# A change to a kernel

A Trainium2 kernel in raw Bass. Each change is traced through the code before it is run; then its result is given, and at the end why.

## The inputs

From the reference program:

~~~python
D_MODEL = 1024
BATCH = 1
SEQ = 256
DEPTH = 4
N_MIXERS = 3
N_META = 16
BLOCK_Q = 128
RMS_EPS = 1e-6
SB_HEADS = 8
SB_HEAD_DIM = D_MODEL // SB_HEADS
SB_SCALE = 1.0 / math.sqrt(SB_HEAD_DIM)
MLA_HEADS = 8
MLA_NOPE_DIM = 128
MLA_ROPE_DIM = 64
MLA_V_DIM = 128
MLA_Q_RANK = 3 * D_MODEL // 8
MLA_KV_RANK = D_MODEL // 4
MLA_SCALE = 1.0 / math.sqrt(MLA_NOPE_DIM + MLA_ROPE_DIM)
ROPE_THETA = 10000.0
RW_HEAD_DIM = 64
RW_HEADS = D_MODEL // RW_HEAD_DIM
RW_DECAY_LORA = 64
RW_A_LORA = 64
RW_GATE_LORA = 160
RW_LN_EPS = 64e-5
D_FF = ((8 * D_MODEL // 3 + 127) // 128) * 128
N_SB = (DEPTH + 2) // 3
N_MLA = (DEPTH + 1) // 3
N_RWKV = DEPTH // 3
kernel_name = 'hybrid_sb_mla_rwkv7_macaron'
_drawn_inputs = setup_inputs
def setup_inputs(seed: int = 0) -> dict:
    key = jax.random.key(seed)
    counter = [0]
    def nxt():
        counter[0] += 1
        return jax.random.fold_in(key, counter[0])
    def nrm(shape, scale):
        return jax.random.normal(nxt(), shape, jnp.float32) * scale
    def gain(shape):
        return 1.0 + nrm(shape, 0.05)
    d = D_MODEL
    mla_in_w = MLA_Q_RANK + MLA_KV_RANK + MLA_ROPE_DIM
    return {
        'x': nrm((BATCH, SEQ, d), 1.0),
        'meta_tokens': nrm((N_META, d), 1.0),
        'norm_gains': gain((DEPTH, 3, 2, d)),
        'ffn_w_in': nrm((DEPTH, 2, d, 2 * D_FF), d ** -0.5),
        'ffn_w_out': nrm((DEPTH, 2, D_FF, d), D_FF ** -0.5),
        'sb_w_in': nrm((N_SB, d, 3 * SB_HEADS * SB_HEAD_DIM), d ** -0.5),
        'sb_w_out': nrm((N_SB, SB_HEADS * SB_HEAD_DIM, d), (SB_HEADS * SB_HEAD_DIM) ** -0.5),
        'mla_w_in': nrm((N_MLA, d, mla_in_w), d ** -0.5),
        'mla_q_norm': gain((N_MLA, MLA_Q_RANK)),
        'mla_kv_norm': gain((N_MLA, MLA_KV_RANK)),
        'mla_w_uq': nrm((N_MLA, MLA_Q_RANK, MLA_HEADS * (MLA_NOPE_DIM + MLA_ROPE_DIM)), MLA_Q_RANK ** -0.5),
        'mla_w_ukv': nrm((N_MLA, MLA_KV_RANK, MLA_HEADS * (MLA_NOPE_DIM + MLA_V_DIM)), MLA_KV_RANK ** -0.5),
        'mla_w_out': nrm((N_MLA, MLA_HEADS * MLA_V_DIM, d), (MLA_HEADS * MLA_V_DIM) ** -0.5),
        'rw_mix': jax.random.uniform(nxt(), (N_RWKV, 6, d), jnp.float32),
        'rw_w_in': nrm((N_RWKV, 3, d, d), d ** -0.5),
        'rw_w0': jax.random.uniform(nxt(), (N_RWKV, d), jnp.float32, -6.0, -1.0),
        'rw_w1': nrm((N_RWKV, d, RW_DECAY_LORA), d ** -0.5),
        'rw_w2': nrm((N_RWKV, RW_DECAY_LORA, d), 0.3 * RW_DECAY_LORA ** -0.5),
        'rw_a0': nrm((N_RWKV, d), 0.1),
        'rw_a1': nrm((N_RWKV, d, RW_A_LORA), d ** -0.5),
        'rw_a2': nrm((N_RWKV, RW_A_LORA, d), 0.3 * RW_A_LORA ** -0.5),
        'rw_g1': nrm((N_RWKV, d, RW_GATE_LORA), d ** -0.5),
        'rw_g2': nrm((N_RWKV, RW_GATE_LORA, d), RW_GATE_LORA ** -0.5),
        'rw_k_k': 0.85 + nrm((N_RWKV, d), 0.05),
        'rw_k_a': gain((N_RWKV, d)),
        'rw_r_k': nrm((N_RWKV, RW_HEADS, RW_HEAD_DIM), 0.1),
        'rw_ln_w': gain((N_RWKV, d)),
        'rw_ln_b': nrm((N_RWKV, d), 0.01),
        'rw_w_out': nrm((N_RWKV, d, d), d ** -0.5),
    }
def setup_inputs(seed=0):
    import zlib
    import numpy as np
    out = dict(_drawn_inputs(seed))
    spreads = {}
    factors = {'rw_w1': 4.462, 'rw_w2': 4.647, 'rw_a0': 2.753, 'rw_ln_b': 8.0}
    for name, (base, spread) in spreads.items():
        noise = np.random.default_rng([zlib.crc32(name.encode()), seed]).standard_normal(out[name].shape)
        drawn = base * np.exp(spread * noise) if base else spread * noise
        out[name] = __import__('jax').numpy.asarray(drawn.astype(out[name].dtype))
    for name, factor in factors.items():
        out[name] = (out[name] * factor).astype(out[name].dtype)
    return out
~~~

## The kernel

This version passes the check below. Parts that the changes do not touch are left out, as marked.

~~~python
from contextlib import ExitStack
import numpy as np
import concourse.bass as bass
from concourse import mybir
from concourse.alu_op_type import AluOpType as ALU
ACT = mybir.ActivationFunctionType
AX = mybir.AxisListType
F32, F32R, BF16 = mybir.dt.float32, mybir.dt.float32r, mybir.dt.bfloat16
P = 128
D = 1024
DT_ = D // P
META, SEQ = 16, 256
L = META + SEQ
# ... lines 14 to 26 left out
NCH, LEVELS = 5, 6
PAIRS = 4
NEG = -1e30
TC = 64
LP = 320
# ... lines 32 to 38 left out
        self.name, self.start, self.units, self.blocks, self.array, self.first = name, start, units, blocks, array, first
        self.iters = units // RING
        self.name_key = (name, start)
def sections(plan):
    out, at, seen = [], 0, {}
    for name, units, blocks, array in plan:
        out.append(Section(name, at, units, blocks, array, seen.get(array, 0)))
        seen[array] = seen.get(array, 0) + units
        at += units
# ... lines 48 to 63 left out
class Steps:
    def __init__(self, eng, sem):
        self.eng, self.sem, self.n = eng, sem, 0
    def link(self, ins):
        ins.then_inc(self.sem, 1)
        self.n += 1
        self.eng.wait_ge(self.sem, self.n)
def build(nc, A, out, layers):
    secs = sections(plan_of(layers))
    ctx = ExitStack()
    with ctx:
        sb = lambda name, shape, dt=F32: ctx.enter_context(nc.sbuf_tensor(name, shape, dt))
        sem = lambda name: ctx.enter_context(nc.semaphore(name))
# ... lines 77 to 80 left out
        pend, pad1 = sb("pend", [P, DT_, NCH - 1]), sb("pad1", [P, 1])
# ... lines 82 to 86 left out
        bc = lambda cols, width: cols.unsqueeze(2).broadcast_to([P, cols.shape[1], width])
# ... lines 88 to 96 left out
        bank = [ctx.enter_context(nc.psum_tensor(f"bank{b}", [P, 512], F32)) for b in range(8)]
# ... lines 98 to 100 left out
        with ExitStack() as place:
            ps = lambda name, shape, dt=F32: place.enter_context(nc.sbuf_tensor(name, shape, dt))
            hid_hi, hid_lo = ps("hid_hi", [P, FT, L], F32R), ps("hid_lo", [P, FT, L], F32R)
            gs, up, sg, hid = (ps(n, [P, 2, L]) for n in ("gs", "up", "sg", "hid"))
        with ExitStack() as place:
            ps = lambda name, shape, dt=F32: place.enter_context(nc.sbuf_tensor(name, shape, dt))
# ... lines 107 to 109 left out
        with ExitStack() as place:
            ps = lambda name, shape, dt=F32: place.enter_context(nc.sbuf_tensor(name, shape, dt))
# ... lines 112 to 125 left out
        with ExitStack() as place:
            ps = lambda name, shape, dt=F32: place.enter_context(nc.sbuf_tensor(name, shape, dt))
            before = ps("before", [P, 4 * DT_ * L])
            r_, k_, w_, a_, v_ = (ps(n, [P, DT_, LP]) for n in ("r_", "k_", "w_", "a_", "v_"))
            g_ = ps("g_", [P, DT_, L])
        with ExitStack() as place:
            ps = lambda name, shape, dt=F32: place.enter_context(nc.sbuf_tensor(name, shape, dt))
            xx, lt = ps("xx", [P, DT_, L]), ps("lt", [P, 4, L])
            lr_hi, lr_lo = ps("lr_hi", [P, 4, L], F32R), ps("lr_lo", [P, 4, L], F32R)
        with ExitStack() as place:
            ps = lambda name, shape, dt=F32: place.enter_context(nc.sbuf_tensor(name, shape, dt))
            cs, ex, ex2, ex3 = (ps(n, [P, DT_, L]) for n in ("cs", "ex", "ex2", "ex3"))
        xplace.close()
        with ExitStack() as place:
            ps = lambda name, shape, dt=F32: place.enter_context(nc.sbuf_tensor(name, shape, dt))
            yl, aml = ps("yl", [P, DT_, LP]), ps("aml", [P, DT_, LP])
            spare = ps("spare", [P, 2 * CAP * 2 * P - 2 * DT_ * LP])
            tb, tk, u_ = ps("tb", [P, DT_, LP]), ps("tk", [P, DT_, LP]), ps("u_", [P, DT_, 64])
            tv, am, rb, rk = (ps(n, [P, DT_, LP]) for n in ("tv", "am", "rb", "rk"))
            ysq, ystd, yrs = (ps(n, [P, 2, L]) for n in ("ysq", "ystd", "yrs"))
        tinv, inv, akv, sa, states = a_, k_, v_, am, a_
        edge = lambda s, k: raw[:, s, DT_ * P + TC * k:DT_ * P + TC * k + TC]
        m_lower, m_upper, m_upper_eq = (edge(0, k) for k in range(3))
        m_level = [edge((3 + k) // 6, (3 + k) % 6) for k in range(LEVELS)]
        ident64, centre64 = edge(1, 3), edge(1, 4)
        pick = lambda k: raw[:, 1, DT_ * P + 5 * TC + 8 * (k % 4):DT_ * P + 5 * TC + 8 * (k % 4) + 8]
        spread = lambda k: raw[0:8, 2 + k % 4 // 2, DT_ * P + P * (k % 2):DT_ * P + P * (k % 2) + P]
        bones, restart = consts[:, C0:C0 + P], consts[:, C0 + P:C0 + P + L]
# ... lines 154 to 161 stand in the diff
        hi_ready, lo_ready = sem("hi_ready"), sem("lo_ready")
        unit_used = sem("unit_used")
        bank_free = [sem(f"bank_free{b}") for b in range(8)]
        sg_ready, hid_made, hhi_made, hid_ready = sem("sg_ready"), sem("hid_made"), sem("hhi_made"), sem("hid_ready")
        hg_hi_ready, hsq_ready, hacc_ready, hsum_done = (sem(n) for n in ("hg_hi_ready", "hsq_ready", "hacc_ready", "hsum_done"))
        sq_ready, sq_free = sem("sq_ready"), sem("sq_free")
        sum_done, log_ready, rstd_ready = sem("sum_done"), sem("log_ready"), sem("rstd_ready")
        apply_ready, h_ready = sem("apply_ready"), sem("h_ready")
        xf_ready, xhi_ready, x_ready = sem("xf_ready"), sem("xhi_ready"), sem("x_ready")
        kkraw_ready, tile_done = sem("kkraw_ready"), sem("tile_done")
        cbf_ready = sem("cbf_ready")
        z_ready, zraw_ready, zneg_ready, zexp_ready, zln_ready = sem("z_ready"), sem("zraw_ready"), sem("zneg_ready"), sem("zexp_ready"), sem("zln_ready")
        zsp_ready, r_ready = sem("zsp_ready"), sem("r_ready")
        o_ready, ohi_ready = sem("o_ready"), sem("ohi_ready")
        vt_done = sem("vt_done")
        rot_ready = sem("rot_ready")
        zq_ready, ntop_ready, exp_ready, p_ready, pT_done = (sem(n) for n in ("zq_ready", "ntop_ready", "exp_ready", "p_ready", "pT_done"))
        xx_ready, xm_ready, lt_ready, lhi_ready = sem("xx_ready"), sem("xm_ready"), sem("lt_ready"), sem("lhi_ready")
        rwc_loaded, kprime_ready = sem("rwc_loaded"), sem("kprime_ready")
        kksq_ready, kkmax_ready, kklog_ready, kkroot_ready, head_sum = (sem(n) for n in ("kksq_ready", "kkmax_ready", "kklog_ready", "kkroot_ready", "head_sum"))
        csprev_ready, pprev_ready, pinv_ready, pinc_ready = (sem(n) for n in ("csprev_ready", "pprev_ready", "pinv_ready", "pinc_ready"))
        bonus_ready, ops_ready = sem("bonus_ready"), sem("ops_ready")
        tok_done, gram_done, akv_done, y_done, z_done = (sem(n) for n in ("tok_done", "gram_done", "akv_done", "y_done", "z_done"))
        level0_made, tinv0_ready, inv0_ready, aml_ready, tinv_ready = (sem(n) for n in ("level0_made", "tinv0_ready", "inv0_ready", "aml_ready", "tinv_ready"))
        u_done, sa_done, s_done, out_done = (sem(n) for n in ("u_done", "sa_done", "s_done", "out_done"))
        ysq_ready, var_done, yrs_ready, yrs_spread = (sem(n) for n in ("ysq_ready", "var_done", "yrs_ready", "yrs_spread"))
        scaled_gate_ready, offset_made, offset_ready, yg_ready = (sem(n) for n in ("scaled_gate_ready", "offset_made", "offset_ready", "yg_ready"))
        dve_chain = sem("dve_chain")
        stored = sem("stored")
        block = ctx.enter_context(nc.Block())
        def rounds(eng, sec, body, ahead, peel=False):
            if peel:
                body(0, lambda s: ahead(sec, 1, s))
            if sec.iters > 1 + peel:
                with eng.Fori(1 if peel else 0, sec.iters - 1) as i:
                    body(i, lambda s: ahead(sec, i + 1, s))
            after = following[sec.name_key]
# ... lines 199 to 209 left out
        def _(pe):
# ... lines 211 to 213 left out
            cols = lambda: slice(n["cut"], L)
            def claim(b):
                pe.wait_ge(bank_free[b], uses[b] + 1)
                uses[b] += 1
# ... lines 218 to 413 left out
            def latent_attention(cut):
# ... lines 415 to 446 left out
                for t in range(5):
                    claim(4 + t % 4)
# ... lines 449 to 455 left out
                def scores(hd):
                    a, c = 4 + hd % 2, 6 + hd % 2
                    claim(a)
                    claim(c)
                    za, zc = bank[a], bank[c]
                    parts = ((za[:, 0:128], 0, slice(0, P), causal_bf, za[:, 0:128]),
                             (za[:, 128:384], P, slice(0, 2 * P), causal_bf, za[:, 256:384]),
                             (zc[:, 0:256], TAIL, slice(0, 2 * P), None, None),
                             (zc[:, 256:384], TAIL, slice(TAIL, L), causal_tail_bf, zc[:, 256:384]))
                    for g, (o, q0, keys, mask, where) in enumerate(parts):
# ... lines 466 to 470 left out
                def transposed(hd):
                    z = hd % 2
                    pe.wait_ge(p_ready, hd + 1)
                    claim(z)
                    o = bank[z]
                    for at, src in ((0, pa[:, z, 0:128]), (128, pa[:, z, 128:256]), (272, pa[:, z, 256:384])):
                        nc.tensor.transpose(o[:, at:at + P], src, ident)
                    for at, k0 in ((256, 0), (400, 128), (416, 256)):
                        last = nc.tensor.matmul(o[:, at:at + 16], pb[:, z, k0:k0 + P], ident[:, 112:128], start=True, stop=True)
# ... lines 480 to 492 left out
            def time_mixing(cut):
# ... lines 494 to 498 left out
                def second(s, j):
# ... lines 500 to 502 left out
                product(next(take), second, lambda s, k: None, each_tile=True)
                product(next(take), whole, x_ready_first())
                def head_sums(tiles, first_bank, banks):
                    for k in tiles:
                        b = first_bank + k % banks
                        claim(b)
# ... lines 509 to 517 left out
                uses_at["v"] = list(uses)
                taken(0, 1, 2, 3)
                token_copies("tv", v_, centre64, range(PAIRS), None)
                uses_at["bonus"] = list(uses)
                pe.wait_ge(bonus_ready, 1)
                head_sums(range(8), 0, 8)
                grams()
                inversion()
                chain()
                sec = next(take)
# ... lines 528 to 547 stand in the diff
                pe.wait_ge(bank_free[X], first + 1)
                pe.wait_ge(bank_free[X + 1], second + 1)
# ... lines 550 to 562 stand in the diff
                        pe.wait_ge(ops_ready, 1)
                    token_copies("tb", a_, ident64, (p,), None)
                    gram("A", p, w_, a_)
                    if p == 0:
                        pe.wait_ge(ops_ready, 2)
                    gram("Rb", p, a_, r_)
                    if p:
                        key_values(p - 1)
                    if p == 0:
                        pe.wait_ge(ops_ready, 3)
                    token_copies("tk", k_, ident64, (p,), None)
                    gram("Ak", p, k_, w_)
                    gram("Rk", p, k_, r_)
            def inversion():
                steps_ = [(lv, p) for lv in range(1, LEVELS) for p in range(PAIRS)]
                def first_half(lv, p):
                    pe.wait_ge(aml_ready, 2 * (PAIRS * (lv - 1) + p) + 2)
                    if lv == 1:
# ... lines 581 to 592 stand in the diff
                    if g == 2:
                        key_values(PAIRS - 1)
# ... lines 595 to 606 stand in the diff
                for c in range(NCH):
                    for H in range(2):
                        if c:
# ... lines 610 to 617 stand in the diff
                            landed(("Z", LEVELS - 1), 0)
                            landed(("Z", LEVELS - 1), 1)
                        else:
                            landed(("Z", LEVELS - 1), 2)
# ... lines 622 to 639 stand in the diff
                                last.then_inc(sa_done, 1)
                    if c == NCH - 1:
# ... lines 642 to 671 stand in the diff
                    pe.wait_ge(ysq_ready, k + 1)
                    nc.tensor.matmul(bank[4 * (k // 4)][0:8, 0:L], pick(k), ysq[:, k % 2, :], start=k % 4 == 0, stop=k % 4 == 3).then_inc(var_done, 1)
                def spread_roots(half):
                    pe.wait_ge(yrs_ready, half + 1)
                    for k in range(4 * half, 4 * half + 4):
                        b = 4 * half + (k + 1) % 4
                        claim(b)
# ... lines 679 to 692 stand in the diff
                base = n["x"]
                n["x"] += DT_
                def first(sec):
                    for s in range(RING):
                        pe.wait_ge(lo_ready, sec.start + s + 1)
                        pe.wait_ge(bank_free[s], uses[s] + 1)
                    for k in range(DT_):
                        if k == 4:
                            spread_roots(1)
                        pe.wait_ge(x_ready, base + k + 1)
# ... lines 703 to 710 left out
            for at, layer in enumerate(layers):
# ... lines 712 to 751 left out
        def _(act):
            n = dict(sq=0, sg=0, norm=0, xf=0, h=0, hid=0, head=0, mhead=0, vt=0, hsum=0, log=0, kept=0, cut=0)
            cols = lambda: slice(n["cut"], L)
# ... lines 755 to 762 left out
            def square(src, k, at):
                act.wait_ge(sq_free, at + 1 - n["kept"])
                nc.scalar.activation(sq[:, k % 2, cols()], src, ACT.Square).then_inc(sq_ready, 1)
            def inverse_root(dst, b, width, doubled=False):
                n["log"] += 1
                nc.scalar.activation(std[:, cols()], bank[b][:, cols()], ACT.Ln, bias=eps4_col if doubled else eps_col,
                                     scale=(4.0 if doubled else 1.0) / width).then_inc(log_ready, 1)
                act.wait_ge(log_ready, n["log"])
                nc.scalar.activation(dst[:, cols()], std[:, cols()], ACT.Exp, scale=-0.5).then_inc(rstd_ready, 1)
            def norm_in(tiles, width, wait_tile, parts=True):
                for k, src in enumerate(tiles):
                    wait_tile(k)
                    square(src, n["sq"] + k, n["sq"] + k)
                n["sq"] += len(tiles)
                finish_norm(len(tiles), width, n["sq"], parts=parts)
            def finish_norm(count, width, squares, k0=0, b=5, parts=True):
                act.wait_ge(sq_free, 2 + squares - n["kept"])
                inverse_root(bank[b], b, width)
# ... lines 781 to 946 left out
            def time_mixing(cut):
                def parts_of_mix(src, after_unit):
                    act.wait_ge(unit_used, after_unit)
                    for k in range(DT_):
                        n["xm"] += 1
                        act.wait_ge(xm_ready, n["xm"])
                        nc.scalar.activation(x_hi[:, k, :], src[:, k, 0:L], ACT.Copy).then_inc(xhi_ready, 1)
# ... lines 954 to 1011 left out
                def evacuate(key, p, done, dst, total=NCH):
                    X, _, _, base = core_at[key, p]
                    for q in range(2):
                        act.wait_ge(done, base + q + 1)
                        nc.scalar.activation(dst(2 * p + q), bank[X + q][:, 0:TC * total], ACT.Copy).then_inc(bank_free[X + q], 1)
# ... lines 1017 to 1023 left out
                for lv in range(1, LEVELS):
                    width = TC * chunks_of(lv)
# ... lines 1026 to 1029 left out
                act.wait_ge(z_done, 2 * PAIRS * (LEVELS - 1))
                for c in range(NCH):
                    if c:
                        split_hi(sec_out, 0, c - 1)
                    for H in range(2):
                        for odd in range(2):
                            act.wait_ge(sa_done, 4 * c + 2 * H + odd + 1)
                            nc.scalar.activation(sa[:, 4 * H + odd:4 * H + 4:2, TC * c:TC * c + TC],
                                                 bank[2 * H + odd][:, 0:P].rearrange("p (s v) -> p s v", s=2), ACT.Copy).then_inc(bank_free[2 * H + odd], 1)
                def squared(k):
                    act.wait_ge(out_done, k + 1)
# ... lines 1041 to 1043 left out
                def head_roots(half):
                    act.wait_ge(var_done, 4 * half + 4)
                    nc.scalar.activation(ystd[0:8, half, :], bank[4 * half][0:8, 0:L], ACT.Ln, bias=ln_eps_col[0:8, :]).then_inc(bank_free[4 * half], 1)
                    act.wait_ge(bank_free[4 * half], uses_at["ln"][4 * half] + 3)
                    nc.scalar.activation(yrs[0:8, half, :], ystd[0:8, half, :], ACT.Exp, scale=-0.5).then_inc(yrs_ready, 1)
# ... lines 1049 to 1078 left out
        def _(pool):
            n = dict(apply=0, xhi=0, cut=0)
            take = iter(secs)
            def split_lo(sec, i, s, first=False):
                u = sec.start + RING * i + s
                pool.wait_ge(hi_ready, u + 1)
                half = sec.blocks * P if sec.array.startswith("rw_") else (sec.blocks + 1) // 2 * P
# ... lines 1086 to 1113 left out
            def low_parts_of(src, ring=DT_):
                for k in range(DT_):
                    n["xhi"] += 1
                    pool.wait_ge(xhi_ready, n["xhi"])
                    nc.gpsimd.tensor_tensor(x_lo[:, k, :], src[:, k % ring, 0:L], x_hi[:, k, :], ALU.subtract).then_inc(x_ready, 1)
            def time_mixing():
# ... lines 1120 to 1144 left out
                def level_part(lv, p):
                    total = chunks_of(lv)
                    if lv > 1:
                        pool.wait_ge(y_done, core_at[("Y", lv - 1), p][3] + 2)
# ... lines 1149 to 1151 left out
                for p in range(PAIRS):
                    X, first, second, _ = core_at["A", p]
                    pool.wait_ge(bank_free[X], first + 1)
                    pool.wait_ge(bank_free[X + 1], second + 1)
                    pool.wait_ge(gram_done, core_at["Rb", p][3] + 2)
# ... lines 1157 to 1176 left out
                pool.wait_ge(sa_done, 4 * NCH)
# ... lines 1178 to 1213 left out
        def _(dve):
# ... lines 1215 to 1360 left out
            def latent_attention(layer):
# ... lines 1362 to 1368 left out
                for hd in range(NH):
                    half = slice(64, 128) if hd % 2 == 0 else slice(0, 64)
# ... lines 1371 to 1373 left out
                for t in range(5):
                    b, src = 4 + t % 4, (qr[:, t, :] if t < 4 else lat[:, 5, :])
# ... lines 1376 to 1417 left out
            def time_mixing(layer):
# ... lines 1419 to 1422 left out
                for step in range(DT_ + 2):
# ... lines 1424 to 1431 left out
                    if step >= 2:
                        mix_tile(step - 2, 3, w_)
                n["xf"] += DT_
                for which, dst in ((4, a_), (5, g_), (1, k_), (0, r_), (2, v_)):
# ... lines 1436 to 1451 left out
                steps.link(nc.vector.tensor_scalar_mul(w_[:, :, 0:L], w_[:, :, 0:L], -float(np.exp(-0.5))))
                for k in range(DT_):
                    last = nc.vector.tensor_tensor_scan(cs[:, k, :], restart, w_[:, k, 0:L], 0.0, ALU.mult, ALU.add)
                steps.link(last)
                nc.vector.tensor_tensor(ex3[:, :, :], cs[:, :, :], w_[:, :, 0:L], ALU.subtract).then_inc(csprev_ready, 1)
                steps.link(nc.vector.scalar_tensor_tensor(ex2[:, :, :], a_[:, :, 0:L], -1.0, wide(V_KA), ALU.add, ALU.mult))
                for x in (r_, k_, w_, a_, v_):
# ... lines 1459 to 1476 left out
                for k in range(DT_):
                    last = nc.vector.scalar_tensor_tensor(ex[:, k, :], r_[:, k, 0:L], one(V_RK + k), k_[:, k, 0:L], ALU.mult, ALU.mult)
# ... lines 1479 to 1481 left out
                steps.link(nc.vector.scalar_tensor_tensor(w_[:, :, 0:L], m[:, :, :], -1.0, ex3[:, :, :], ALU.mult, ALU.mult))
# ... lines 1483 to 1486 left out
                nc.vector.tensor_tensor(r_[:, :, 0:L], r_[:, :, 0:L], cs[:, :, :], ALU.mult).then_inc(ops_ready, 1)
                nc.vector.tensor_tensor(k_[:, :, 0:L], k_[:, :, 0:L], ex2[:, :, :], ALU.mult).then_inc(ops_ready, 1)
                for e in range(2):
                    f = slice(64 * e, 64 * e + 64)
                    for odd in range(2):
                        steps.link(nc.vector.tensor_copy(pend[f, odd ^ e:DT_:2, :], cs[f, odd:DT_:2, TC - 1:TC * (NCH - 1):TC]))
# ... lines 1493 to 1502 left out
                last_product(sec_out, layer, 1, (layer, 2))
            def masked_grams():
                def masked(key, p, dst, mask):
                    X, _, _, base = core_at[key, p]
                    for q in range(2):
                        dve.wait_ge(gram_done, base + q + 1)
                        nc.vector.tensor_tensor(chunks(dst(2 * p + q)), chunks(bank[X + q][:, 0:LP]), per_chunk(mask, NCH),
                                                ALU.mult).then_inc(bank_free[X + q], 1)
                def level0(p):
# ... lines 1512 to 1517 stand in the diff
                    if p:
                        level0(p - 1)
                    masked("Ak", p, lambda s: yl[:, s, :], m_upper)
                    masked("Rk", p, lambda s: rk[:, s, :], m_upper_eq)
                level0(PAIRS - 1)
            def inverse_steps():
                for lv in range(1, LEVELS):
                    width = TC * chunks_of(lv)
                    for p in range(PAIRS):
                        X, first, second, base = core_at[("Z", lv), p]
                        for q in range(2):
                            s = 2 * p + q
                            dve.wait_ge(z_done, base + q + 1)
                            nc.vector.tensor_tensor(inv[:, s, 0:width], inv[:, s, 0:width], bank[X + q][:, 0:width],
                                                    ALU.add).then_inc(bank_free[X + q], 1)
# ... lines 1533 to 1542 stand in the diff
                    if c:
                        for H in range(2):
                            for odd in range(2):
                                dve.wait_ge(u_done, 4 * (c - 1) + 2 * H + odd + 1)
                                nc.vector.tensor_tensor(u_[:, 4 * H + odd:4 * H + 4:2, :], two(2 * H + odd), akv[:, 4 * H + odd:4 * H + 4:2, TC * c:TC * c + TC],
                                                        ALU.add).then_inc(bank_free[2 * H + odd], 1)
                    if c == NCH - 1:
                        break
                    for H in range(2):
                        for odd in range(2):
                            dve.wait_ge(s_done, 4 * c + 2 * H + odd + 1)
                            nc.vector.tensor_tensor(states[:, 4 * H + odd:4 * H + 4:2, TC * (c + 1):TC * (c + 1) + TC], two(4 + 2 * H + odd),
                                                    pend[:, 4 * H + odd:4 * H + 4:2, c:c + 1].broadcast_to([P, 2, TC]),
                                                    ALU.mult).then_inc(bank_free[4 + 2 * H + odd], 1)
            def head_norm():
# ... lines 1558 to 1566 left out
                def finished_tile(k, made):
                    dve.wait_ge(bank_free[made[0]], made[1])
# ... lines 1569 to 1574 left out
                made = {}
                for half in range(2):
                    for k in range(4 * half, 4 * half + 4):
                        made[k] = normed_tile(k)
                        if k % 4:
                            finished_tile(k - 1, made[k - 1])
                    finished_tile(4 * half + 3, made[4 * half + 3])
            dve.wait_ge(loaded, 32)
            for at, layer in enumerate(layers):
                if at == 0:
# ... lines 1585 to 1587 left out
                    for k, src in ((0, ident), (1, consts[:, 4 * P:5 * P]), (2, consts[:, 5 * P:6 * P]), (3, consts[:, 6 * P:7 * P])):
                        nc.vector.tensor_copy(cbf[:, P * k:P * k + P], src)
# ... lines 1590 to 1593 left out
                swiglu(layer, 2, (layers[at + 1], 0) if at + 1 < len(layers) else None)
# ... lines 1595 to 1604 left out
def constants():
# ... lines 1606 to 1613 left out
    inv = (np.float32(10000.0) ** (-np.arange(32, dtype=np.float32) / np.float32(32))).astype(np.float32)
    ang = (pos[None, :] * inv[np.arange(P) % 32][:, None]).astype(np.float32)
# ... lines 1616 to 1625 left out
def mixing_constants():
    p, q = np.arange(P)[:, None], np.arange(P)[None, :]
    cols = [np.where(p // 64 == q // 64, 1.0 / 64, 0), np.broadcast_to((np.arange(L) % TC != 0)[None, :], (P, L))]
    return np.ascontiguousarray(np.concatenate([np.asarray(c, np.float32) for c in cols], 1))
def mixing_masks():
    p, q = np.arange(P)[:, None], np.arange(P)[None, :]
    i, j = np.arange(P)[:, None] % TC, np.arange(TC)[None, :]
    levels = [(i >> (lv + 1) == j >> (lv + 1)) & ((i >> lv) % 2 == 1) & ((j >> lv) % 2 == 0) for lv in range(LEVELS)]
# ... lines 1634 to 1638 left out
    for s, parts in enumerate(slots):
# ... lines 1640 to 1642 left out
def arrays(a, layers=range(DEPTH)):
# ... lines 1644 to 1646 left out
    out["h0"] = np.ascontiguousarray(h0.T.reshape(DT_, P, L).transpose(1, 0, 2))
    out["gains"] = np.ascontiguousarray(a["norm_gains"].reshape(DEPTH * 6 * DT_, P).T)
    out["consts"] = constants()
    col = lambda v: v.reshape(-1, P).T
# ... lines 1651 to 1676 left out
def kernel(**inputs):
# ... lines 1678 to 1681 left out
    A = {k[3:]: nc.dram_tensor(k, v.shape, F32, kind="ExternalInput").ap() for k, v in given.items()}
# ... lines 1683 to 1687 left out
~~~

## The check

Each version is built for the chip and then run in the instruction-level simulator with its race detector on. The run must end, and the outputs must be finite and agree with the reference within bounds. A version can fail by a data race, a semaphore race, a deadlock, NaN or inf, wrong values, a read of memory that it has not written, or a refusal by the build. The simulator fills memory that was never written with NaN and refuses most reads of bytes that still belong to an earlier tile.

## Change 1, to the kernel above

~~~diff
--- before.py
+++ after.py
@@ -154,8 +154,11 @@
         per_chunk = lambda mk, count: mk.unsqueeze(1).broadcast_to([P, count, TC])
         chunks = lambda ap: ap.rearrange("p (t c) -> p t c", c=TC)
         chunks_of = lambda lv: NCH if lv < 4 else NCH - 1
-        heads_of = lambda p: (((2 * p, 0), (2 * p, 1)), ((2 * p + 1, 1), (2 * p + 1, 0)))
+        heads_of = lambda p: ((2 * p, 0), (2 * p + 1, 1), (2 * p, 1), (2 * p + 1, 0))
         slot_of = lambda j, e: j if e == 0 else j ^ 1
+        half_at = lambda side: slice(64 * side, 64 * side + 64)
+        at_features = lambda j, e: half_at(e)
+        at_tokens = lambda j, e: half_at(j % 2)
         core_at = {}
         loaded, consts_loaded = sem("loaded"), sem("consts_loaded")
         raw_arrived = [sem(f"raw_arrived{s}") for s in range(RING)]
@@ -528,20 +531,19 @@
                 head_outputs_and_projection(sec)
                 sum_output(following[sec.name_key])
             counts = dict(tok=0, gram=0, akv=0, y=0, z=0, item=0)
-            def item(key, p, done, name, left, right, total=NCH):
+            def item(key, p, done, name, come_from, go_to, left, right, total=NCH):
                 X = 2 * (counts["item"] % 4)
                 counts["item"] += 1
                 claim(X)
                 claim(X + 1)
                 core_at[key, p] = X, uses[X], uses[X + 1], counts[name]
-                for half, heads in enumerate(heads_of(p)):
-                    for T in range(total):
-                        for j, e in heads:
-                            s, f = slot_of(j, e), slice(64 * e, 64 * e + 64)
-                            last = nc.tensor.matmul(bank[X + s % 2][f, TC * T:TC * T + TC], left(f, j, s, T), right(f, j, s, T),
-                                                    start=T == 0, stop=T == total - 1)
-                            if half and T == total - 1:
-                                last.then_inc(done, 1)
+                for T in range(total):
+                    for at, (j, e) in enumerate(heads_of(p)):
+                        s, f = slot_of(j, e), come_from(j, e)
+                        last = nc.tensor.matmul(bank[X + s % 2][go_to(j, e), TC * T:TC * T + TC], left(f, j, s, T), right(f, j, s, T),
+                                                start=T == 0, stop=T == total - 1)
+                        if at % 2 and T == total - 1:
+                            last.then_inc(done, 1)
                 counts[name] += 2
             def landed(key, p):
                 X, first, second, _ = core_at[key, p]
@@ -550,13 +552,13 @@
             cc = lambda T: slice(TC * T, TC * T + TC)
             def token_copies(key, src, matrix, pairs, ready):
                 for p in pairs:
-                    item(key, p, tok_done, "tok", lambda f, j, s, T: src[f, j, cc(T)], lambda f, j, s, T: matrix[f, :])
+                    item(key, p, tok_done, "tok", at_features, at_tokens, lambda f, j, s, T: src[f, j, cc(T)], lambda f, j, s, T: matrix[f, :])
             def gram(key, p, left, right):
-                item(key, p, gram_done, "gram", lambda f, j, s, T: left[f, j, cc(T)], lambda f, j, s, T: right[f, j, cc(T)])
+                item(key, p, gram_done, "gram", at_features, at_tokens, lambda f, j, s, T: left[f, j, cc(T)], lambda f, j, s, T: right[f, j, cc(T)])
             def key_values(p):
                 landed("Ak", p)
                 landed("tv", p)
-                item("akv", p, akv_done, "akv", lambda f, j, s, T: yl[f, s, cc(T)], lambda f, j, s, T: tv[f, s, cc(T)])
+                item("akv", p, akv_done, "akv", at_tokens, at_tokens, lambda f, j, s, T: yl[f, s, cc(T)], lambda f, j, s, T: tv[f, s, cc(T)])
             def grams():
                 for p in range(PAIRS):
                     if p == 0:
@@ -581,12 +583,11 @@
                         pe.wait_ge(inv0_ready, 2 * p + 2)
                     else:
                         landed(("Z", lv - 1), p)
-                    item(("Y", lv), p, y_done, "y", lambda f, j, s, T: aml[f, s, cc(T)], lambda f, j, s, T: inv[f, s, cc(T)], chunks_of(lv))
+                    item(("Y", lv), p, y_done, "y", at_tokens, at_features, lambda f, j, s, T: aml[f, s, cc(T)], lambda f, j, s, T: inv[f, s, cc(T)], chunks_of(lv))
                 def second_half(lv, p):
                     landed(("Y", lv), p)
-                    if lv > 1:
-                        pe.wait_ge(tinv_ready, 2 * (PAIRS * (lv - 2) + p) + 2)
-                    item(("Z", lv), p, z_done, "z", lambda f, j, s, T: tinv[f, s, cc(T)], lambda f, j, s, T: yl[f, s, cc(T)], chunks_of(lv))
+                    pe.wait_ge(tinv_ready, 2 * (p + 1) if lv == 1 else 2 * PAIRS + 3 * (PAIRS * (lv - 2) + p + 1))
+                    item(("Z", lv), p, z_done, "z", at_features, at_tokens, lambda f, j, s, T: tinv[f, s, cc(T)], lambda f, j, s, T: yl[f, s, cc(T)], chunks_of(lv))
                 for g in range(len(steps_) + 2):
                     if g < len(steps_):
                         first_half(*steps_[g])
@@ -595,12 +596,9 @@
                     if g >= 2:
                         second_half(*steps_[g - 2])
             def half_heads(H):
-                for half in range(2):
-                    for i in range(2):
-                        for e in ((0, 1), (1, 0))[half]:
-                            j = 4 * H + 2 * i + half
-                            s = slot_of(j, e)
-                            yield j, e, s, slice(64 * e, 64 * e + 64), s % 2, slice(64 * i, 64 * i + 64), i == 0, i == 1, half == 1 and i == 1
+                for i in range(2):
+                    for at, (j, e) in enumerate(heads_of(2 * H + i)):
+                        yield j, e, slot_of(j, e), slot_of(j, e) % 2, slice(64 * i, 64 * i + 64), i == 0, i == 1, i == 1 and at % 2 == 1
             def chain():
                 for p in range(PAIRS):
                     landed("akv", p)
@@ -610,8 +608,10 @@
                             taken(4 + 2 * H, 5 + 2 * H)
                             claim(2 * H)
                             claim(2 * H + 1)
-                            for j, e, s, f, odd, col, first, end, fin in half_heads(H):
-                                last = nc.tensor.matmul(bank[2 * H + odd][f, col], w_[f, j, cc(c)], states[f, s, cc(c)], start=first, stop=end)
+                            for j, e, s, odd, col, first, end, fin in half_heads(H):
+                                f = at_features(j, e)
+                                last = nc.tensor.matmul(bank[2 * H + odd][at_tokens(j, e), col], w_[f, j, cc(c)], states[f, s, cc(c)],
+                                                        start=first, stop=end)
                                 if fin:
                                     last.then_inc(u_done, 1)
                         elif H == 0:
@@ -622,18 +622,24 @@
                             landed(("Z", LEVELS - 1), 3)
                             landed(("Z", 3), 2)
                             landed(("Z", 3), 3)
+                    if c < NCH - 1:
+                        for H in range(2):
+                            claim(4 + 2 * H)
+                            claim(5 + 2 * H)
+                            for j, e, s, odd, col, first, end, fin in half_heads(H):
+                                f = at_features(j, e)
+                                if c:
+                                    nc.tensor.matmul(bank[4 + 2 * H + odd][f, col], ident64[f, :], states[f, s, cc(c)], start=first, stop=False)
                     for H in range(2):
                         if c < NCH - 1:
-                            claim(4 + 2 * H)
-                            claim(5 + 2 * H)
-                            for j, e, s, f, odd, col, first, end, fin in half_heads(H):
-                                if c:
-                                    nc.tensor.matmul(bank[4 + 2 * H + odd][f, col], ident64[f, :], states[f, s, cc(c)], start=first, stop=False)
-                                nc.tensor.matmul(bank[4 + 2 * H + odd][f, col], tk[f, s, cc(c)], tv[f, s, cc(c)], start=first and c == 0,
-                                                 stop=False)
+                            for j, e, s, odd, col, first, end, fin in half_heads(H):
+                                f = at_tokens(j, e)
+                                nc.tensor.matmul(bank[4 + 2 * H + odd][at_features(j, e), col], tk[f, s, cc(c)], tv[f, s, cc(c)],
+                                                 start=first and c == 0, stop=False)
                         claim(2 * H)
                         claim(2 * H + 1)
-                        for j, e, s, f, odd, col, first, end, fin in half_heads(H):
+                        for j, e, s, odd, col, first, end, fin in half_heads(H):
+                            f = at_tokens(j, e)
                             last = nc.tensor.matmul(bank[2 * H + odd][f, col], inv[f, s, cc(c)], u_[f, s, :] if c else akv[f, s, cc(0)],
                                                     start=first, stop=end)
                             if fin:
@@ -642,30 +648,32 @@
                         break
                     for H in range(2):
                         taken(2 * H, 2 * H + 1)
-                        for j, e, s, f, odd, col, first, end, fin in half_heads(H):
-                            last = nc.tensor.matmul(bank[4 + 2 * H + odd][f, col], tb[f, s, cc(c)], sa[f, s, cc(c)], start=False, stop=end)
+                        for j, e, s, odd, col, first, end, fin in half_heads(H):
+                            f = at_tokens(j, e)
+                            last = nc.tensor.matmul(bank[4 + 2 * H + odd][at_features(j, e), col], tb[f, s, cc(c)], sa[f, s, cc(c)],
+                                                    start=False, stop=end)
                             if fin:
                                 last.then_inc(s_done, 1)
             def head_outputs_and_projection(sec):
-                def outputs(p):
+                def chunk_of(T):
+                    return slice(TC * T, TC * T + min(TC, L - TC * T))
+                def within_chunks(p):
                     claim(2 * p)
                     claim(2 * p + 1)
-                    for heads in (((2 * p, 0), (2 * p + 1, 1)), ((2 * p, 1), (2 * p + 1, 0))):
-                        for T in range(NCH):
-                            width = min(TC, L - TC * T)
-                            col, src = slice(TC * T, TC * T + width), slice(TC * T, TC * T + width)
-                            for j, e in heads:
-                                s, f = slot_of(j, e), slice(64 * e, 64 * e + 64)
-                                nc.tensor.matmul(bank[j][f, col], tv[f, s, cc(T)], rk[f, s, src], start=T == 0, stop=False)
-                            if T:
-                                for j, e in heads:
-                                    s, f = slot_of(j, e), slice(64 * e, 64 * e + 64)
-                                    nc.tensor.matmul(bank[j][f, col], states[f, s, cc(T)], r_[f, j, src], start=False, stop=False)
-                            for j, e in heads:
-                                s, f = slot_of(j, e), slice(64 * e, 64 * e + 64)
-                                last = nc.tensor.matmul(bank[j][f, col], sa[f, s, cc(T)], rb[f, s, src], start=False, stop=T == NCH - 1)
-                                if T == NCH - 1 and j % 2 != e:
-                                    last.then_inc(out_done, 1)
+                    for T in range(NCH):
+                        for j, e in heads_of(p):
+                            s, f = slot_of(j, e), at_tokens(j, e)
+                            nc.tensor.matmul(bank[j][at_features(j, e), chunk_of(T)], tv[f, s, cc(T)], rk[f, s, chunk_of(T)], start=T == 0, stop=False)
+                        for j, e in heads_of(p):
+                            s, f = slot_of(j, e), at_tokens(j, e)
+                            nc.tensor.matmul(bank[j][at_features(j, e), chunk_of(T)], sa[f, s, cc(T)], rb[f, s, chunk_of(T)], start=False, stop=False)
+                def across_chunks(p):
+                    for T in range(1, NCH):
+                        for j, e in ((2 * p, 0), (2 * p, 1), (2 * p + 1, 0), (2 * p + 1, 1)):
+                            s, f = slot_of(j, e), at_features(j, e)
+                            last = nc.tensor.matmul(bank[j][f, chunk_of(T)], states[f, s, cc(T)], r_[f, j, chunk_of(T)], start=False, stop=T == NCH - 1)
+                            if T == NCH - 1 and e:
+                                last.then_inc(out_done, 1)
                 def variance(k):
                     if k % 4 == 0:
                         claim(k)
@@ -679,14 +687,18 @@
                         nc.tensor.matmul(bank[b][:, 0:L], spread(k), yrs[0:8, half, :], start=True, stop=True).then_inc(yrs_spread, 1)
                 taken(0, 1, 2, 3, 4, 5, 6, 7)
                 uses_at["ln"] = list(uses)
-                outputs(0)
-                outputs(1)
+                within_chunks(0)
+                within_chunks(1)
+                across_chunks(0)
+                within_chunks(2)
+                across_chunks(1)
                 variance(0)
                 variance(1)
-                outputs(2)
+                within_chunks(3)
+                across_chunks(2)
                 variance(2)
                 variance(3)
-                outputs(3)
+                across_chunks(3)
                 spread_roots(0)
                 for k in range(4, 8):
                     variance(k)
@@ -1512,6 +1524,9 @@
                     for s in (2 * p, 2 * p + 1):
                         dve.wait_ge(tinv0_ready, s + 1)
                         nc.vector.transpose(inv[:, s, :], tinv[:, s, :]).then_inc(inv0_ready, 1)
+                    dve.wait_ge(inv0_ready, 2 * p + 2)
+                    for side in range(2):
+                        nc.vector.transpose(tinv[half_at(1 - side), 2 * p + 1, :], inv[half_at(side), 2 * p + 1, :]).then_inc(tinv_ready, 1)
                 for p in range(PAIRS):
                     masked("A", p, lambda s: am[:, s, :], m_lower)
                     masked("Rb", p, lambda s: rb[:, s, :], m_upper_eq)
@@ -1533,10 +1548,12 @@
                         if lv == LEVELS - 1:
                             continue
                         width_next = TC * chunks_of(lv + 1)
-                        for q, made in ((0, first), (1, second)):
-                            s = 2 * p + q
-                            dve.wait_ge(bank_free[X + q], made + 1)
-                            nc.vector.transpose(tinv[:, s, 0:width_next], inv[:, s, 0:width_next]).then_inc(tinv_ready, 1)
+                        w = slice(0, width_next)
+                        dve.wait_ge(bank_free[X], first + 1)
+                        nc.vector.transpose(tinv[:, 2 * p, w], inv[:, 2 * p, w]).then_inc(tinv_ready, 1)
+                        dve.wait_ge(bank_free[X + 1], second + 1)
+                        for side in range(2):
+                            nc.vector.transpose(tinv[half_at(1 - side), 2 * p + 1, w], inv[half_at(side), 2 * p + 1, w]).then_inc(tinv_ready, 1)
             def chain():
                 two = lambda b: bank[b][:, 0:P].rearrange("p (s v) -> p s v", s=2)
                 for c in range(NCH):
~~~

### Trace

1. The hunks in order.
- Helpers: `heads_of` becomes a flat order of four heads; `half_at`, `at_features` (half e) and `at_tokens` (half j%2) are new.
- `item`: gains `come_from`/`go_to`, with T as the outer loop; banks X, X+1, semaphore `done`.
- `token_copies`, `gram`, `key_values`: choose input and output halves.
- `inversion`: Y goes tokens to features, Z features to tokens; `tinv_ready` counts change.
- `half_heads` and `chain`: new yields; the identity matmuls on banks 4-7 are hoisted.
- `head_outputs_and_projection`: `outputs` is split into `within_chunks`/`across_chunks`, and `out_done` moves.
- Vector `level0`: two extra transposes into `tinv` per pair.
- Vector `inverse_steps`: the odd slot is transposed with its halves swapped, 3 increments per pair.

2. Layout for p=0. The order is (0,0), (1,1), (0,1), (1,0), with slots 0, 0, 1, 1. Token halves are 0, 1, 0, 1 and feature halves 0, 1, 1, 0. Each slot therefore holds two heads on distinct halves under either convention. Even slots agree; odd slots hold features and tokens on swapped halves. No two heads collide inside a slot.

3. `item` with total=5. Do `start=T == 0` flags clear another head's bits? Bank X receives (0,0) on half 0 and (1,1) on half 1; X+1 receives (0,1) on half 0 and (1,0) on half 1. By the Trainium skill's PSUM page a start clears the bank only on the quadrants written, so each head clears its own half. T=1..4 write fresh columns whose bits are clear, so they overwrite. Closed.

4. Increments: `at % 2 and T == total - 1` fires at at=1 (bank X finished) and at=3 (bank X+1 finished). Consumers use base+q+1: q=0 is X, q=1 is X+1. The Trainium skill's TensorE page states that MATMULs complete in program order, so one increment covers both halves and all T. `counts[name] += 2` agrees. Closed.

5. Operand halves. `gram` reads w_, a_, r_, k_ at half e of tile j and writes token halves; the masks and `ident64` are per-64 constants for both halves (`i = arange(P) % TC` in `mixing_masks`), though the array-filling lines are left out. `token_copies` writes tb, tk, tv on token halves. `key_values` reads yl and tv on token halves and gives akv on token halves. Every pair of operands shares a half, and the evacuations keep partitions. Closed.

6. Inversion. Y reads aml and inv at tokens and writes yl at features. Z reads `tinv[f, s]` and `yl[f, s]` at features, so tinv in odd slots must be half-swapped; output lands at tokens and is added to inv there. `transpose(tinv[half_at(1 - side), 2 * p + 1, ...], inv[half_at(side), ...])` writes exactly that swap, since features = 1 - tokens in odd slots. Even slots keep the plain transpose.

7. First tinv. GpSimd writes `tinv` in token layout; Vector makes `inv` from it, then waits `inv0_ready, 2 * p + 2` and transposes back into the other half. Is the read of old tinv finished before the overwrite? Both inv transposes carry `inv0_ready`, so yes, and the new inv is complete too. The 32-block transposes applied twice restore each block. A 64 by 320 operand divides by 32. The tile engines of GpSimd are done with the slot, as `tinv0_ready, s + 1` was waited for. tinv aliases a_: GpSimd waited for `gram_done` of Rb p, behind which PE no longer reads that pair of a_. Closed.

8. Counts of `tinv_ready`. level0 gives 2 per pair: second_half(1, p) waits 2(p+1), at p=3 8. inverse_steps gives 3 per pair: (1,0) reaches 11, and second_half(2,0) waits 8+3*1=11. A middle trip, (3,2): wait 8+3*(4+3)=29; increments through (2,2) are 8+3*7=29. Last, (5,3): 8+3*16=56, and level0 with levels 1 to 4 produces 8+48=56. One engine increments. No shortfall and no early pass.

9. Write after read in inverse_steps: tinv of (lv,p) is overwritten after `z_done, base + q + 1` for both q, so PE has finished reading it. The inv reads follow `bank_free[X] >= first + 1` and `bank_free[X + 1] >= second + 1`. Closed.

10. `half_heads(0)`: i=0 gives slots 0,0,1,1 with start; i=1 gives slots 2,2,3,3 with end. fin falls on odd=0, then odd=1, matching `u_done` 4(c-1)+2H+odd+1, as well as the `sa_done` and `s_done` waits. `two` maps column group i to slot 4H+odd+2i. States and pend are feature-half, u_, akv and sa token-half; the u, tk, tb and inv matmuls follow that. Closed.

11. Hoisted identity. At c=0 none is issued and tk carries `first and c == 0`. At c=1..3 identity has start=first for both column groups before any tk add, and tb adds last with stop=end. The claims of 4..7 occur once per c as before. States are covered by the earlier `taken(4 + 2 * H, 5 + 2 * H)`. No missing wait.

12. Is there a bank conflict between row tiles? In bank 5, head (0,1): identity comes from rows 64-127 to half 1, tk from rows 0-63 to half 1. These are different row tiles in one bank and quadrant, with no semaphore between. The Trainium skill's PSUM page says simultaneous writes of that kind collide. For H=0, 8 matmuls of H=1 lie between; for H=1, 16 lie between (tk and inv of H=0). They are kept apart by issue distance and in-order completion, not by a wait. Completion in order does not by itself forbid overlapping; the skill does not say how many suffice. This stays a risk, not an established conflict.

13. The same question for outputs. Bank 0 head (0,1): within uses rows 0-63, across uses rows 64-127. `within_chunks(1)`, 40 matmuls, separates them; for pair 3, `across_chunks(2)` and two variances do. Inside within, bank 2p always uses row half 0 and bank 2p+1 row half 1. In `item`, row tiles sharing a bank write different halves. These places are better separated than step 12.

14. Output flags: within starts at T=0 per half and adds sa·rb; across adds T=1..4 on already written columns. `out_done` fires in order j=2p, 2p+1 when e=1 at T=4, after everything for that bank. Old order was the same.

15. Deadlock: variance(0) claims bank 0, freed after out_done 1, issued in across(0). variances 2 and 3 need tiles 2 and 3, issued in across(1). within(2) and (3) claim banks 4-7, which `taken(0..7)` has already waited for. Claim counts per bank are unchanged, so `uses_at["ln"][..] + 3` holds. Closed.

16. Legality: the new transposes have one SBUF input, starts 0 or 64, 64 partitions. Other matmul tiles start at 0 or 64. No new buffer.

17. Weighing: layout, counts and flags all close. The riskiest new access is the unsemaphored switch of row tiles into one bank half in `chain`, closed only by the hoisted identity loop that places 8 or more matmuls in between. A bank conflict there would be the first failure; a pass is the likelier forecast.

Verdict before the run: it passes the check (chance of passing: 77 in 100).

### Result

The version failed with a data race.

~~~text
PsumBankConflict: PSUM bank conflict (core 0): PE WRITE(bank5) and the earlier PE WRITE(bank5) both use PSUM bank 5, partitions 64-95, and nothing orders them: the earlier instruction is PE instruction #11886 and engine PE is only synchronized with PE instructions through #11863. PSUM collision: two Tensor Engine matmuls from different row tiles (stationary operands at SBUF partitions 64 and 0, tiling mode 64x64) write the same PSUM bank quadrant (partitions 64-127 and 64-127) without ordering. The PE array runs different row tiles of one tiling mode concurrently; on trn2 this is NRT error 1004 (PSUM_COLLISION) at 4 or more fp32 columns per matmul and silently wrong sums at 1-2 columns.
Prior Instruction I-6457 :  PE Matmult out=[dt.float32@bank5_set+32832:[[512, 64], [1, 64]]] in=[dt.float32@a__set+164864:[[2560, 64], [1, 64]], dt.float32@raw_set+363072:[[5632, 64], [1, 64]]] start_tensor_calc=False stop_tensor_calc=False tile_size=(64, 64) tile_position=(64, 64) 
Current Instruction I-6471 :  PE Matmult out=[dt.float32@bank5_set+32768:[[512, 64], [1, 64]]] in=[dt.float32@tv_set+384:[[2560, 64], [1, 64]], dt.float32@tk_set+384:[[2560, 64], [1, 64]]] start_tensor_calc=False stop_tensor_calc=False tile_size=(64, 64) tile_position=(0, 64) 
~~~

## Trying a fix

Step 12 found it: I-6457 is the bank 5 identity matmul from row 64, I-6471 the tk/tv matmul from row 0, both on partitions 64-127. Issue distance orders nothing; PE must wait on the earlier product's semaphore. Step 13's within/across pairs need the same.

~~~diff
--- before.py
+++ after.py
@@ -191,4 +191,5 @@
         scaled_gate_ready, offset_made, offset_ready, yg_ready = (sem(n) for n in ("scaled_gate_ready", "offset_made", "offset_ready", "yg_ready"))
         dve_chain = sem("dve_chain")
+        rows_done = sem("rows_done")
         stored = sem("stored")
         block = ctx.enter_context(nc.Block())
@@ -630,7 +631,11 @@
                                 f = at_features(j, e)
                                 if c:
-                                    nc.tensor.matmul(bank[4 + 2 * H + odd][f, col], ident64[f, :], states[f, s, cc(c)], start=first, stop=False)
+                                    last = nc.tensor.matmul(bank[4 + 2 * H + odd][f, col], ident64[f, :], states[f, s, cc(c)], start=first, stop=False)
+                            if c:
+                                last.then_inc(rows_done, 1)
                     for H in range(2):
                         if c < NCH - 1:
+                            if c:
+                                pe.wait_ge(rows_done, 2 * (c - 1) + H + 1)
                             for j, e, s, odd, col, first, end, fin in half_heads(H):
                                 f = at_tokens(j, e)
@@ -667,6 +672,8 @@
                         for j, e in heads_of(p):
                             s, f = slot_of(j, e), at_tokens(j, e)
-                            nc.tensor.matmul(bank[j][at_features(j, e), chunk_of(T)], sa[f, s, cc(T)], rb[f, s, chunk_of(T)], start=False, stop=False)
+                            last = nc.tensor.matmul(bank[j][at_features(j, e), chunk_of(T)], sa[f, s, cc(T)], rb[f, s, chunk_of(T)], start=False, stop=False)
+                    last.then_inc(rows_done, 1)
                 def across_chunks(p):
+                    pe.wait_ge(rows_done, 2 * (NCH - 2) + p + 1)
                     for T in range(1, NCH):
                         for j, e in ((2 * p, 0), (2 * p, 1), (2 * p + 1, 0), (2 * p + 1, 1)):
~~~

Each switch of row tile now follows a wait on the last matmul of the earlier group. The chain increments `rows_done` twice for c=1..3, six in all; `across_chunks(p)` then waits for 7+p, which `within_chunks(p)` supplies earlier in PE order, so no wait blocks. Later increments follow the counted ones on PE. Risks are the extra semaphore and a wrong-value fault hidden so far; the layout argument makes passing likelier. Chance of passing: 87 in 100.

The patched version passed the check.

The pass confirms the ordering in `chain` and in the outputs; the patched version was not run on a chip. The patch cures the fault and keeps the hoist and the split. The waits also hold back products that keep their row tile, such as those into banks 4 and 6. No run tested either wait alone; the one message concerned bank 5 only. The printed code shows no further place to mend.

## Why change 1 failed

The deciding rule is in the Trainium skill's PSUM page and in the message: different row tiles of one tiling mode may not write one bank quadrant at the same time, and software must order them. Before the change, `slice(64 * e, 64 * e + 64)` chose both the input and the output half, so each quadrant saw one row tile between claims. An actual overlap gives error 1004 at these 64 columns; whether this spacing overlaps on a chip is not run.

The trace in hindsight. Step 12 went wrong. It found the bank quadrant, both row tiles and the rule, then let it go: "kept apart by issue distance and in-order completion, not by a wait". Distance was taken for order. For H=0 the printed hunk has no wait on the identity matmuls before tk; the claims of banks 6 and 7 in between wait only for those banks to be freed.

Step 12's 8 matmuls for H=0 lie between the whole identity group and the whole tk group. The reported pair has 11 between its two matmuls, since the earlier one is the identity for head (2,1) and the later one is tk for head (0,1).

Step 11's "No missing wait" is false as well: the patched version needs its first wait on `rows_done` between these identity and tk matmuls.

Step 13 is false where it takes "better separated" as a closing: `within_chunks` and `across_chunks` change row tile in heads (2p,1) and (2p+1,0), with no semaphore between. The patched version orders these too.

Step 17 called the switch "closed" by issue spacing, which orders nothing.

To carry over. When a change moves a matmul's input half or its output half, list every row tile that writes each bank quadrant. Where two of them differ in one tiling mode, the later write must come after a wait, directly or through another engine's semaphore, for the completion of the earlier one, or after an explicit drain; issue distance and program order do not count.
